# A change to a kernel

A Trainium2 kernel in raw Bass. Each change is traced through the code before it is run; then its result is given, and at the end why.

## The inputs

From the reference program:

~~~python
D_MODEL = 2048
BATCH = 1
SEQ = 256
DEPTH = 2
HEAD_DIM = 128
N_MIX_HEADS = D_MODEL // HEAD_DIM
N_ATTN_HEADS = 3 * N_MIX_HEADS // 4
N_SGU_GROUPS = N_MIX_HEADS - N_ATTN_HEADS
SGU_GROUP = HEAD_DIM
ATTN_WIDTH = N_ATTN_HEADS * HEAD_DIM
SGU_WIDTH = N_SGU_GROUPS * SGU_GROUP
MIX_IN = 3 * ATTN_WIDTH + 2 * SGU_WIDTH
CHUNK = 128
DILATED_BRANCHES = ((128, 1), (512, 4), (2048, 16))
BRANCH_BLOCK = 128
ROPE_THETA = 500000.0
ROPE_DIM = HEAD_DIM // 4
CONV_WIDTH = 3
D_FF = -(-8 * D_MODEL // (3 * 256)) * 256
N_EVEN = (DEPTH + 1) // 2
N_ODD = DEPTH // 2
EPS = 1e-6
kernel_name = "hybrid_dilated_attn_sgu_shortconv_adaln"
_drawn_inputs = setup_inputs
def setup_inputs(seed: int = 0) -> dict:
    key = jax.random.key(seed)
    ks = jax.random.split(key, 20)
    nrm = jax.random.normal
    f32 = jnp.float32
    d = D_MODEL
    x = nrm(ks[0], (BATCH, SEQ, d), f32)
    c = nrm(ks[1], (BATCH, d), f32)
    positions = (jnp.arange(SEQ, dtype=jnp.int32)[None, :]
                 + jax.random.randint(ks[2], (BATCH, 1), 0, 4096, dtype=jnp.int32))
    ada_w = nrm(ks[3], (DEPTH, d, 6 * d), f32) * (0.5 * d ** -0.5)
    ada_b = nrm(ks[4], (DEPTH, 6 * d), f32) * 0.02
    norm_mix = 1.0 + 0.02 * nrm(ks[5], (DEPTH, d), f32)
    norm_ffn = 1.0 + 0.02 * nrm(ks[6], (DEPTH, d), f32)
    ab_w_in = nrm(ks[7], (N_EVEN, d, MIX_IN), f32) * d ** -0.5
    sgu_w = nrm(ks[8], (N_EVEN, N_SGU_GROUPS, CHUNK, CHUNK), f32) * CHUNK ** -0.5
    sgu_b = 1.0 + 0.1 * nrm(ks[9], (N_EVEN, N_SGU_GROUPS, CHUNK), f32)
    ab_w_out = nrm(ks[10], (N_EVEN, ATTN_WIDTH + SGU_WIDTH, d), f32) * (ATTN_WIDTH + SGU_WIDTH) ** -0.5
    conv_w_in = nrm(ks[11], (N_ODD, d, 3 * d), f32) * d ** -0.5
    conv_w = nrm(ks[12], (N_ODD, CONV_WIDTH, d), f32) * CONV_WIDTH ** -0.5
    conv_w_out = nrm(ks[13], (N_ODD, d, d), f32) * d ** -0.5
    ffn_w_gate = nrm(ks[14], (DEPTH, d, D_FF), f32) * d ** -0.5
    ffn_w_up = nrm(ks[15], (DEPTH, d, D_FF), f32) * d ** -0.5
    ffn_w_down = nrm(ks[16], (DEPTH, D_FF, d), f32) * D_FF ** -0.5
    final_norm = 1.0 + 0.02 * nrm(ks[17], (d,), f32)
    return {"x": x, "c": c, "positions": positions, "ada_w": ada_w, "ada_b": ada_b,
            "norm_mix": norm_mix, "norm_ffn": norm_ffn, "ab_w_in": ab_w_in,
            "sgu_w": sgu_w, "sgu_b": sgu_b, "ab_w_out": ab_w_out,
            "conv_w_in": conv_w_in, "conv_w": conv_w, "conv_w_out": conv_w_out,
            "ffn_w_gate": ffn_w_gate, "ffn_w_up": ffn_w_up, "ffn_w_down": ffn_w_down,
            "final_norm": final_norm}
def setup_inputs(seed=0):
    import zlib
    import numpy as np
    out = dict(_drawn_inputs(seed))
    spreads = {}
    factors = {'norm_mix': 4.439, 'norm_ffn': 6.395, 'sgu_b': 4.6, 'final_norm': 2.832}
    for name, (base, spread) in spreads.items():
        noise = np.random.default_rng([zlib.crc32(name.encode()), seed]).standard_normal(out[name].shape)
        drawn = base * np.exp(spread * noise) if base else spread * noise
        out[name] = __import__('jax').numpy.asarray(drawn.astype(out[name].dtype))
    for name, factor in factors.items():
        out[name] = (out[name] * factor).astype(out[name].dtype)
    return out
~~~

## The kernel

This version passes the check below. Parts that the changes do not touch are left out, as marked.

~~~python
from contextlib import ExitStack
import numpy as np
import concourse.bass as bass
from concourse import mybir
F32 = mybir.dt.float32
F32R = mybir.dt.float32r
I32 = mybir.dt.int32
ALU = mybir.AluOpType
ACT = mybir.ActivationFunctionType
AX_X = mybir.AxisListType.X
P = 128
D = 2048
S = 256
KT = D // P
HEADS = 12
GROUPS = 4
D_FF = 5632
COLS = 512
SCALE = float(P) ** -0.5
EPS = 1e-6
ROPE_DIM = 32
HALF = ROPE_DIM // 2
ROPE_THETA = 500000.0
MASKED = -1e30
BRANCHES = ((128, 1), (512, 4), (2048, 16))
HALF_PI = float(np.pi / 2)
SIN_MAX = 3.1415925
TWO_PI_A = 6.28125
TWO_PI_B = round((2 * np.pi - TWO_PI_A) * 2**19) / 2**19
TWO_PI_C = 2 * np.pi - TWO_PI_A - TWO_PI_B
ROUND = 12582912.0
RAW = 8
HIGH = 6
ADA_SLOTS = 6
ADA_COLS = 1024
SH_M, SC_M, G_M, SH_F, SC_F, G_F = range(6)
U_IN, U_OUT, U_F0, U_CI, U_CO, U_F1, U_END = 0, 44, 60, 192, 240, 256, 388
PIECES = 2 * U_END
Q, K, V, SG_U, SG_V = (0, 1, 2), (3, 4, 5), (6, 7, 8), 9, 10
IN_ORDER = (0, 3, 6, 1, 4, 7, 2, 5, 8, 10, 9)
EARLY = 6
VISITS = ([(c, (0,)) for c in IN_ORDER]
          + [(c, (k,)) for k in (1, 2, 3) for c in IN_ORDER[:EARLY]]
          + [(c, (1, 2, 3)) for c in IN_ORDER[EARLY:]])
IN_UNITS = [(v, c, k) for v, (c, ks) in enumerate(VISITS) for k in ks]
LAST = {c: v for v, (c, ks) in enumerate(VISITS)}
UNIT_OF = {v: max(u for u, x in enumerate(IN_UNITS) if x[0] == v) for v in range(len(VISITS))}
VISIT_AT = {u: v for v, u in UNIT_OF.items()}
BEFORE = {v: w for v, (c, ks) in enumerate(VISITS) for w in range(v) if VISITS[w][0] == c}
SEEDED = [v for v in BEFORE if len(VISITS[v][1]) == 1]
KEPT = {c: n for n, c in enumerate((0, 3, 1, 4, 2, 5, 9, 10))}
FIRST_OF = {k: min(u for u, x in enumerate(IN_UNITS) if x[2] == k) for k in range(4)}
G_OUT = len(VISITS)
CHUNKS = 11
HALVES = (range(0, 6), range(6, 11))
FEED_UNITS = 12 * CHUNKS
F_VISITED = 4
F_UNITS = [(k, c, w) for k in range(4) for c in range(F_VISITED) for w in range(2)]
GROUP_UNITS = ([len(ks) for c, ks in VISITS] + 4 * [4] + len(F_UNITS) * [1] + (12 - 2 * F_VISITED) * [4] + 4 * [6]
# ... lines 60 to 62 left out
G_CI = G_F0 + 30 + 6 * F_VISITED
G_CO, G_F1 = G_CI + 12, G_CI + 16
GROUP_END = [sum(GROUP_UNITS[:g + 1]) - 1 for g in range(len(GROUP_UNITS))]
OUT_UNITS = ([(n, k) for ks in ((0, 1), (3, 2)) for n in range(2) for k in ks]
             + [(n, k) for n in range(2, 4) for k in range(4)])
OUT_LAST = {n: u for u, (n, k) in enumerate(OUT_UNITS)}
GROUP_END[G_OUT:G_OUT + 4] = [U_OUT + OUT_LAST[n] for n in range(4)]
CLOSING = {2 * u + 1: g for g, u in enumerate(GROUP_END)}
USED_TO = [0]
for _v in range(PIECES):
    USED_TO.append(USED_TO[-1] + (_v not in CLOSING))
def visited(f, c):
    return f == 0 and c < F_VISITED
def gate_group(f, c):
    if f:
        return G_F1 + 2 * c + (4 if c >= 6 else 0)
    if c < F_VISITED:
        return G_F0 + 6 * F_VISITED + 2 * c
    return G_F0 + 6 * F_VISITED + 2 * c + (4 if c >= 6 else 0)
def chunk_frames(f, half):
    at = [{}, {}, {}]
    for i, c in enumerate(half):
        first = 6 * F_VISITED + 2 * c
        for d, n in zip(at, (first, first + 1, first + 3) if visited(f, c) else (8 * i + 3, 8 * i + 7, 8 * i + 9)):
            d[n] = c
    return at
ADA = ([(0, SH_M, q) for q in range(4)] + [(0, G_M, n) for n in range(2)]
       + [(0, SH_F, q) for q in range(4)] + [(0, G_F, n) for n in range(2)]
       + [(1, w, n) for w in (SC_M, SH_M, SC_F, G_M, SH_F, G_F) for n in range(2)])
QUARTERS = 4
QUARTER_OF = {j: (k, q) for k, w in ((0, SH_M), (1, SH_F)) for q in range(4) for j in (ADA.index((0, w, q)),)}
GATES = ((0, G_M), (0, G_F), (1, G_M), (1, G_F))
OPS = [(j, k) for j in range(len(ADA)) for k in range(KT)]
ANGLES_AT, TRIG_AT = 3, 5
REDUCE_AT = {9: 1, 15: 2, 21: 3}
def is_row(j):
    return ADA[j][1] in (G_M, G_F)
def cols_done(layer, which, n):
    return COLS_BEFORE[ADA.index((layer, which, n)), 0] + 1
def rows_done(layer, which, n):
    return ROWS_BEFORE[ADA.index((layer, which, n)), 1] + 1
def norm_mod(k, layer, which, q):
    return cols_done(layer, which, q // 2 if k > 1 else q)
def norm_gain(k, q):
    return 8 + 2 * (k - 2) + q // 2 + 1 if k > 1 else 4 * k + q + 1
ADA_PACE = ((-1, KT), (8, 32), (20, 64), (U_F0 - 1, 130), (U_F0 + 17, 160), (U_F0 + 42, 192), (U_F1 + 14, 384), (U_END, 384))
def ada_to(u):
    for (u0, a0), (u1, a1) in zip(ADA_PACE, ADA_PACE[1:]):
        if u <= u1:
            return a0 + (a1 - a0) * (max(u, u0) - u0) // (u1 - u0)
SCORE_UNIT = (28, 29, 30, 33, 34, 35, 36, 37, 38, 39, 41, 42)
SCORE_AT = {u: n for n, u in enumerate(SCORE_UNIT)}
QK_TURNS = ((26, 0, 0, 0), (28, 0, 1, 0), (27, 0, 0, 1), (29, 0, 1, 1), (30, 1, 0, 0), (32, 1, 1, 0),
            (34, 1, 0, 1), (35, 1, 1, 1), (36, 2, 0, 0), (37, 2, 1, 0), (38, 2, 0, 1), (40, 2, 1, 1))
QK_TURNS = tuple(sorted(QK_TURNS))
QK_AT = {u: [b for b, q in enumerate(QK_TURNS) if q[0] == u] for u in range(46)}
QK_INDEX = {q[1:]: b for b, q in enumerate(QK_TURNS)}
BOUNDARY = [u + d for u in (U_F0, U_CI, U_F1) for d in (-2, -1, 0, 1)]
ADA_REDUCE = {}
for j in range(QUARTERS, len(ADA)):
    u = next(u for u in range(U_END) if ada_to(u) > OPS.index((j, KT - 1))) + 2
    free = [v for v in range(u, U_END) if v - 4 not in SCORE_UNIT and v not in BOUNDARY]
    ADA_REDUCE[j] = tuple(free[:2]) if is_row(j) else tuple(free[:1])
F_TURNS = {max(ADA_REDUCE[j][0], U_F0 + q + 1): q for j, (k, q) in QUARTER_OF.items() if k and q}
ADA_AT = {u: [(j, n) for j, at in ADA_REDUCE.items() for n, v in enumerate(at) if v == u] for u in range(U_END)}
REDUCED = [(q, 0) for q in range(QUARTERS)] + [r for u in range(U_END) for r in ADA_AT[u]]
RED_INDEX = {r: n for n, r in enumerate(REDUCED)}
ROWS_BEFORE = {r: sum(is_row(j) for j, n in REDUCED[:i]) for i, r in enumerate(REDUCED)}
COLS_BEFORE = {r: i - ROWS_BEFORE[r] for i, r in enumerate(REDUCED)}
RES = ([(G_OUT + n, n, t, n == 3) for n in range(4) for t in range(2)]
# ... lines 133 to 137 left out
RES_GATE = ((0, G_M), (0, G_F), (0, G_F), (1, G_M), (1, G_F), (1, G_F))
R_OUT, R_F0, R_CO, R_F1 = 0, 8, 24, 32
BY_VE = [sum(r[3] for r in RES[:i]) for i in range(len(RES) + 1)]
BY_POOL = [i - BY_VE[i] for i in range(len(RES) + 1)]
NORM_RES = (None, R_OUT, R_F0 + 8, R_CO, R_F1 + 8)
NORM_OF = {r: k for k in range(1, 5) for r in range(NORM_RES[k], NORM_RES[k] + 8)}
SCALED_VE = [(1, 0), (1, 1)] + [(k, i) for k in (2, 3) for i in (0, 2)]
SCALED_SA = [(k, i) for k in range(4) for i in range(8) if (k, i) not in SCALED_VE]
TURN_BANKS = ((4, 5, 6), (4, 5, 6), (4, 5, 6), (4, 5, 6))
TURNS = 2 * [[(t, q) for q in range(4) for t in range(2)]] + 3 * [((0, 0), (0, 1), (1, 0), (1, 1), (0, 2), (1, 2), (0, 3), (1, 3))]
def reduced_by(u):
    done = [is_row(j) for v in range(u + 1) for j, n in ADA_AT[v]]
    return sum(done), len(done) - sum(done)
def heads_by(u):
    return sum(v + 4 <= u for v in SCORE_UNIT)
def acc_bank(g, t):
    return 2 * (g % 2) + t
def mod_column(layer, which, n):
    return 6 * KT * layer + KT * which + n
def decoder_kernel(nc, x_in, c_col, pos, ada_w, ada_b, g_mix, g_ffn, w_in, sgu_w, sgu_b, w_out,
                   conv_in, conv_w, conv_out, ff_gate, ff_up, ff_down, g_fin, freq_in, ident_in,
                   mask_in, out):
    with ExitStack() as ctx:
        def sb(name, shape, dt=F32):
            return ctx.enter_context(nc.sbuf_tensor(name, shape, dt))
        def sems(names):
            return [ctx.enter_context(nc.semaphore(n)) for n in names.split()]
        ARENA = 68
        sb("arena", [P, ARENA * 256])
        base = nc.sbuf_base - ARENA * 1024
        def at(name, kb, shape, dt=F32):
            return nc.alloc_sbuf_tensor_at(name, [P, *shape], dt, offset=base + kb * 1024)
# ... lines 170 to 195 left out
        final = nc.alloc_sbuf_tensor_at("final", [P, 8, COLS], F32, offset=nc.sbuf_base - KT * 2 * S * 4)
        raw = sb("raw", [P, RAW, 2, COLS])
        wlo = nc.alloc_sbuf_tensor_at("wlo", [P, RAW, 2, COLS], F32R, offset=nc.sbuf_base - RAW * 2 * COLS * 4)
        whi = [sb(f"whi{s}", [P, 2, COLS], F32R) for s in range(HIGH)]
        ada = sb("ada", [P, ADA_SLOTS, ADA_COLS])
        acc = sb("acc", [P, 2, ADA_COLS])
        grow = sb("grow", [P, D])
        tmp = sb("tmp", [P, 2, COLS])
        junk = sb("junk", [P, COLS], mybir.dt.bfloat16)
        warm = sb("warm", [P, 4])
        mod = sb("mod", [P, 12 * KT])
        adab = sb("adab", [P, 12 * KT])
        gain = sb("gain", [P, 4, KT])
        gsc = sb("gsc", [P, KT])
        cact = sb("cact", [P, KT])
        cwt = sb("cwt", [P, 3, KT])
        eps = sb("eps", [P, 2])
        ones = sb("ones", [P, P])
        ident = sb("ident", [P, P])
        sgub = sb("sgub", [P, GROUPS])
        freq = sb("freq", [P, HALF])
        posi = sb("posi", [P, 2], I32)
        posf = sb("posf", [P, 2])
        ang, turns, angc = (sb(n, [P, 2, HALF]) for n in ("ang", "turns", "angc"))
        cosf = sb("cosf", [P, 2, ROPE_DIM])
        sinf = sb("sinf", [P, 2, ROPE_DIM])
        ss = sb("ss", [P, 2, 4])
        ms, std, rstd = (sb(n, [P, 2]) for n in ("ms", "std", "rstd"))
        mx, nmx, den, rden = (sb(n, [P, HEADS, 2]) for n in ("mx", "nmx", "den", "rden"))
        ps = ctx.enter_context(nc.psum_tensor("ps", [P, 8, COLS], F32))
        Q_BANK, S_BANK, P_BANK, O_BANK, ADA_BANK = 4, 5, 6, 7, 7
# ... lines 227 to 230 left out
        hi_ready, lo_ready, piece_used = sems("hi_ready lo_ready piece_used")
        acc_done = sems("acc_done0 acc_done1")
        acc_free = sems("acc_free0 acc_free1 acc_free2 acc_free3")
        ada_step, ada_init, red_done, mod_done, row_done = sems("ada_step ada_init red_done mod_done row_done")
        pool_const, tril_ready, cact_ready, ang_step, trig_ready = sems(
            "pool_const tril_ready cact_ready ang_step trig_ready")
        x_pool, x_ve, sq_done, ms_ready, std_ready, rstd_ready, gsc_ready = sems(
            "x_pool x_ve sq_done ms_ready std_ready rstd_ready gsc_ready")
        xn_ready, turned, hf_ready, hf_ve, h_hi, h_ready = sems("xn_ready turned hf_ready hf_ve h_hi h_ready")
        rope_step, rope_ready, qk_turned, qk_copied = sems("rope_step rope_ready qk_turned qk_copied")
        sc_done, sc_used, mx_done, nmx_ready, e_done, rden_done, p_ready = sems(
            "sc_done sc_used mx_done nmx_ready e_done rden_done p_ready")
        pt_done, pt_copied, o_done, o_hi, o_ready = sems("pt_done pt_copied o_done o_hi o_ready")
        seeded, = sems("seeded")
        gelu_ready, mix_done, gated_ready, sg_turned, sg_hi, sg_ready = sems(
            "gelu_ready mix_done gated_ready sg_turned sg_hi sg_ready")
        y_turned, tap0, tap1, conv_ready = sems("y_turned tap0 tap1 conv_ready")
        gb_turned, cv_ready, cv_hi, cv_done = sems("gb_turned cv_ready cv_hi cv_done")
        act_turned, act_hi, act_ready = sems("act_turned act_hi act_ready")
        gained, out_ready, out_act = sems("gained out_ready out_act")
        N_CONST = 10
        def consumed(engine, v):
            if v in CLOSING:
                engine.wait_ge(acc_done[1], CLOSING[v] + 1)
            else:
                engine.wait_ge(piece_used, USED_TO[v + 1])
        def summed(engine, a):
            j, k = OPS[a]
            engine.wait_ge(ada_step, KT * j + k + 1)
        def scaled(engine, k, i):
            if (k, i) in SCALED_VE:
                engine.wait_ge(hf_ve, 4 * SCALED_VE.index((k, i)) + 4)
            else:
                engine.wait_ge(hf_ready, 4 * SCALED_SA.index((k, i)) + 4)
        def columns_of(v, j):
            layer, which, n = ADA[j]
            if j in QUARTER_OF:
                return v[:, :].rearrange("p (w f) -> p w f", f=KT)[:, which:which + 2, 4 * n:4 * n + 4]
            col = mod_column(layer, which, 8 * n)
            return v[:, col:col + 8]
        def kept_of(c, t):
            return kept[:, KEPT[c], t, :] if c in KEPT else vtok[:, t, COLS * (c - 6):COLS * (c - 5)]
        def fkept_of(c, w):
            return fkept[:, 2 * (2 - c) + w] if c < 3 else fkept3[:, w]
        def whole(engine, c):
            for t in range(2):
                freed(engine, LAST[c], t)
        def freed(engine, g, t):
            engine.wait_ge(acc_free[acc_bank(g, t)], g // 2 + 1)
        def rows(w):
            return w.rearrange("(t p) n -> p t n", p=P)
        def layer_rows(w):
            return w.rearrange("l (t p) n -> l p t n", p=P)
        ada_v, gate_v, up_v, down_v = (layer_rows(w) for w in (ada_w, ff_gate, ff_up, ff_down))
        w_in_v, w_out_v, conv_in_v, conv_out_v = (rows(w) for w in (w_in, w_out, conv_in, conv_out))
        def piece_of(v, k, n):
            return v[:, 2 * k:2 * k + 2, COLS * n:COLS * n + COLS]
# ... lines 288 to 322 left out
            def load_piece(v):
                if v >= RAW:
                    consumed(sp, v - RAW)
                sp.dma_start(raw[:, v % RAW], next(where)).then_inc(raw_loaded[v % RAW], 16)
# ... lines 327 to 364 left out
        def _(pool):
            def rope(i, kind):
# ... lines 367 to 377 left out
                pool.wait_ge(rope_step, 3 * n + 3)
                nc.gpsimd.tensor_tensor(zz, ra[:, :, :, :], rb[:, :, :, :], ALU.add).then_inc(rope_ready, 1)
                pool.wait_ge(rope_ready, n + 1)
            def residual(r):
                g, n, t, on_ve = RES[r]
                freed(pool, g, t)
                xs = x[:, t, COLS * n:COLS * n + COLS]
                nc.gpsimd.tensor_tensor(xs, xs, tmp[:, r % 2, :], ALU.add).then_inc(x_pool, 1)
            nc.gpsimd.memset(ones[:, :], 1.0).then_inc(pool_const, 1)
            nc.gpsimd.memset(eps[:, :], EPS).then_inc(pool_const, 1)
            pool.wait_ge(const_loaded, 16 * N_CONST)
            nc.gpsimd.affine_select(out=wst[:, :, :], in_=wst[:, :, :], compare_op=ALU.is_ge, fill=0.0, base=0,
# ... lines 390 to 403 left out
        def _(sa):
            def hi_piece(v):
                if v >= HIGH:
                    consumed(sa, v - HIGH)
                sa.wait_ge(raw_loaded[v % RAW], 16 * (v // RAW + 1))
                nc.scalar.activation(whi[v % HIGH][:, :, :], raw[:, v % RAW], ACT.Copy).then_inc(hi_ready, 1)
            def hi_next(u, half):
                if 2 * (u + 2) + half < PIECES:
                    hi_piece(2 * (u + 2) + half)
            def keep_row(u):
                for j, n in ADA_AT[u]:
                    if is_row(j):
                        half = ADA[j][2]
                        gate = GATES.index(ADA[j][:2])
                        if gate:
                            g = RES[(R_OUT, R_F0 + 8, R_CO)[gate - 1] + 7][0]
                            freed(sa, g, 1)
                        sa.wait_ge(red_done, RED_INDEX[j, n] + 1)
                        col = ADA_COLS * half + COLS * n
                        nc.scalar.activation(grow[:, col:col + COLS], ps[:, ADA_BANK, :], ACT.Copy).then_inc(row_done, 1)
            def evict(dst, g, t, func=ACT.Copy):
                sa.wait_ge(acc_done[t], g + 1)
                nc.scalar.activation(dst, ps[:, acc_bank(g, t), :], func).then_inc(acc_free[acc_bank(g, t)], 1)
            def seed(src, g, t, before):
                freed(sa, before, t)
                freed(sa, g - 2, t)
                nc.scalar.activation(ps[:, acc_bank(g, t), :], src, ACT.Copy).then_inc(seeded, 1)
            def square_of(s, n, t):
                if s:
                    sa.wait_ge(sq_done, s)
                nc.scalar.activation(junk[:, :], x[:, t, COLS * n:COLS * n + COLS], ACT.Square,
                                     accum_out=ss[:, t, n:n + 1]).then_inc(sq_done, 1)
            def square(r):
                g, n, t, on_ve = RES[r]
                if on_ve:
                    sa.wait_ge(x_ve, BY_VE[r + 1])
                else:
                    sa.wait_ge(x_pool, BY_POOL[r + 1])
                square_of(8 * NORM_OF[r] + r % 8, n, t)
            def norm_std(k, t):
                sa.wait_ge(ms_ready, 2 * k + t + 1)
                nc.scalar.activation(std[:, t:t + 1], ms[:, t:t + 1], ACT.Sqrt, bias=eps[:, 0:1], scale=1.0 / D)\
                    .then_inc(std_ready, 1)
            def norm_xn(k, i):
                t, q = TURNS[k][i]
                sa.wait_ge(rstd_ready, 2 * k + t + 1)
                if i >= 3:
                    sa.wait_ge(turned, 8 * k + i - 2)
                nc.scalar.activation(xns[k][:, i % 3, :], x[:, t, COLS * q:COLS * q + COLS], ACT.Identity,
                                     scale=rstd[:, t:t + 1]).then_inc(xn_ready, 1)
            def norm_scaled(k, i, layer, sh):
                t, q = TURNS[k][i]
                sa.wait_ge(turned, 8 * k + i + 1)
                sa.wait_ge(gsc_ready, norm_gain(k, q))
                sa.wait_ge(mod_done, norm_mod(k, layer, sh, q))
                if 8 * k + i >= 3:
                    sa.wait_ge(h_ready, 8 * k + i - 2)
                for m in range(4):
                    f = 4 * q + m
                    col = mod_column(layer, sh, f)
                    nc.scalar.activation(hfs[k][:, i % 3, P * m:P * m + P], ps[:, TURN_BANKS[k][i % len(TURN_BANKS[k])], P * m:P * m + P], ACT.Identity,
                                         bias=mod[:, col:col + 1], scale=gsc[:, f:f + 1]).then_inc(hf_ready, 1)
            def norm_hi(k, i):
                t, q = TURNS[k][i]
                scaled(sa, k, i)
                nc.scalar.activation(h[:, 4 * q:4 * q + 4, P * t:P * t + P],
                                     hfs[k][:, i % 3, :].rearrange("p (m t) -> p m t", m=4), ACT.Copy).then_inc(h_hi, 1)
            def head_hi(n):
                m = SCORE_AT.get(n - 4)
                if m is not None:
                    sa.wait_ge(o_done, m + 1)
                    nc.scalar.activation(mixed[:, m, 0:S], ps[:, O_BANK, 0:S], ACT.Copy).then_inc(o_hi, 1)
            def norm_quarter(q):
                for i in (2 * q, 2 * q + 1):
                    norm_scaled(0, i, 0, SH_M)
                    norm_hi(0, i)
                for i in (2 * q + 3, 2 * q + 4):
                    if i < 8:
                        norm_xn(0, i)
            def keep_visit(v, t):
                if v not in BEFORE or v in SEEDED:
                    evict(kept_of(VISITS[v][0], t), v, t)
                if v + 2 < G_OUT and v + 2 in SEEDED:
                    seed(kept_of(VISITS[v + 2][0], t), v + 2, t, BEFORE[v + 2])
# ... lines 488 to 569 left out
                                r = (R_F0, R_F1)[f] + 8 + 2 * ((n - nu) // nd - 1)
                                square(r)
                                square(r + 1)
                    u += nu + 4 * nd
            sa.wait_ge(c_loaded, 16)
            nc.scalar.activation(cact[:, :], cact[:, :], ACT.Silu).then_inc(cact_ready, 1)
            for dst, src in ((freq[:, :], freq_in), (posi[:, :], pos), (adab[:, :], ada_b), (gain[:, 0:2, :], g_mix),
                             (gain[:, 2:4, :], g_ffn), (cwt[:, :, :], conv_w), (ident[:, :], ident_in),
                             (mask[:, :], mask_in), (wst[:, :, :], sgu_w), (sgub[:, :], sgu_b)):
                sa.dma_start(dst, src).then_inc(const_loaded, 16)
            sa.wait_ge(pool_const, 2)
            sa.wait_ge(x_loaded, 16)
            for n in range(4):
# ... lines 583 to 593 left out
            for n in range(46):
# ... lines 595 to 617 left out
                for b in QK_AT[n]:
# ... lines 619 to 622 left out
                    nc.scalar.activation(qkT[:, kind, 2 * p:2 * p + 2, :],
                                         ps[:, Q_BANK, :].rearrange("p (h t) -> p h t", h=2), ACT.Copy).then_inc(qk_copied, 1)
                m = SCORE_AT.get(n - 2)
                if m is not None:
                    sa.wait_ge(pt_done, m + 1)
                    if m >= 2:
                        sa.wait_ge(o_done, m - 1)
                    nc.scalar.activation(probT[:, m % 2, :], ps[:, P_BANK, 0:3 * P], ACT.Copy).then_inc(pt_copied, 1)
                head_hi(n)
                m = SCORE_AT.get(n)
# ... lines 633 to 637 left out
                if n == 45:
                    for p in range(2):
                        sa.wait_ge(sg_turned, p + 1)
                        nc.scalar.activation(mixed[:, HEADS + 2 * p:HEADS + 2 * p + 2, 0:S],
                                             ps[:, 6 - p, :].rearrange("p (g t) -> p g t", g=2), ACT.Copy).then_inc(sg_hi, 1)
                if n in REDUCE_AT:
                    norm_quarter(REDUCE_AT[n])
# ... lines 645 to 706 left out
        def _(ve):
            def lo_piece(v):
                ve.wait_ge(hi_ready, v + 1)
                nc.vector.tensor_tensor(wlo[:, v % RAW], raw[:, v % RAW], whi[v % HIGH][:, :, :].bitcast(F32),
                                        ALU.subtract).then_inc(lo_ready, 1)
            def lo_next(u, half):
                if 2 * (u + 2) + half < PIECES:
                    lo_piece(2 * (u + 2) + half)
            def ada_op(a):
                j, k = OPS[a]
                layer, which, n = ADA[j]
                to, src, c = acc[:, j % 2, :], ada[:, a % ADA_SLOTS, :], cact[:, k:k + 1]
                if k == 0 and j >= 2:
                    ve.wait_ge(red_done, RED_INDEX[j - 2, int(is_row(j - 2))] + 1)
                if k == 0 and is_row(j):
                    col = mod_column(layer, which, 8 * n)
                    nc.vector.tensor_tensor(to.rearrange("p (m q) -> p m q", m=8),
                                            ident[:, :].unsqueeze(1).to_broadcast([P, 8, P]),
                                            adab[:, col:col + 8].unsqueeze(2).to_broadcast([P, 8, P]), ALU.mult)\
                        .then_inc(ada_init, 1)
                    ve.wait_ge(ada_init, sum(is_row(i) for i in range(j)) + 1)
                ve.wait_ge(ada_loaded[a % ADA_SLOTS], 16 * (a // ADA_SLOTS + 1))
                if k == 0 and not is_row(j):
                    nc.vector.tensor_scalar(to, src, c, None, ALU.mult).then_inc(ada_step, 1)
                else:
                    if k:
                        ve.wait_ge(ada_step, KT * j + k)
                    nc.vector.scalar_tensor_tensor(out=to, in0=src, scalar=c, in1=to, op0=ALU.mult, op1=ALU.add)\
                        .then_inc(ada_step, 1)
            def ada_ops(u):
                for a in range(ada_to(u - 1), ada_to(u)):
                    ada_op(a)
            def keep_cols(j):
                ve.wait_ge(red_done, RED_INDEX[j, 0] + 1)
                of = ps[:, ADA_BANK, COLS - 8:COLS]
                if j in QUARTER_OF:
                    of = of.rearrange("p (w f) -> p w f", w=2)
                nc.vector.tensor_tensor(columns_of(mod, j), of, columns_of(adab, j), ALU.add).then_inc(mod_done, 1)
            def keep_mod(u):
                for j, n in ADA_AT[u]:
                    if not is_row(j):
                        keep_cols(j)
                        if j in QUARTER_OF:
                            quarter_gain(j)
            def quarter_gain(j):
                k, q = QUARTER_OF[j]
                col = mod_column(0, ADA[j][1] + 1, 4 * q)
                ve.wait_ge(mod_done, cols_done(*ADA[j]))
                nc.vector.scalar_tensor_tensor(out=gsc[:, 4 * q:4 * q + 4], in0=mod[:, col:col + 4], scalar=1.0,
                                               in1=gain[:, 2 * k, 4 * q:4 * q + 4], op0=ALU.add, op1=ALU.mult)\
                    .then_inc(gsc_ready, 1)
            def scale_gain(layer, sc, n, of):
                ve.wait_ge(mod_done, cols_done(layer, sc, n))
                col = mod_column(layer, sc, 8 * n)
                nc.vector.scalar_tensor_tensor(out=gsc[:, 8 * n:8 * n + 8], in0=mod[:, col:col + 8], scalar=1.0,
                                               in1=gain[:, of, 8 * n:8 * n + 8], op0=ALU.add, op1=ALU.mult)\
                    .then_inc(gsc_ready, 1)
            def mean(k, t):
                ve.wait_ge(sq_done, 8 * k + 6 + t + 1)
                nc.vector.tensor_reduce(ms[:, t:t + 1], ss[:, t, :], AX_X, ALU.add).then_inc(ms_ready, 1)
            def inverse(k, t):
                ve.wait_ge(std_ready, 2 * k + t + 1)
                nc.vector.reciprocal(rstd[:, t:t + 1], std[:, t:t + 1]).then_inc(rstd_ready, 1)
            def norm_lo(k, i):
                t, q = TURNS[k][i]
                hi = h[:, 4 * q:4 * q + 4, P * t:P * t + P]
                src = hfs[k][:, i % 3, :].rearrange("p (m t) -> p m t", m=4)
                if k:
                    scaled(ve, k, i)
                    nc.vector.tensor_copy(hi, src).then_inc(h_hi, 1)
                ve.wait_ge(h_hi, 8 * k + i + 1)
                nc.vector.tensor_tensor(h[:, 4 * q:4 * q + 4, S + P * t:S + P * t + P], src, hi.bitcast(F32),
                                        ALU.subtract).then_inc(h_ready, 1)
            def norm_scaled(k, i, layer, sh):
                t, q = TURNS[k][i]
                ve.wait_ge(turned, 8 * k + i + 1)
                ve.wait_ge(gsc_ready, norm_gain(k, q))
                ve.wait_ge(mod_done, norm_mod(k, layer, sh, q))
                for m in range(4):
                    f = 4 * q + m
                    col = mod_column(layer, sh, f)
                    nc.vector.tensor_scalar(hfs[k][:, i % 3, P * m:P * m + P],
                                            ps[:, TURN_BANKS[k][i % len(TURN_BANKS[k])], P * m:P * m + P],
                                            gsc[:, f:f + 1], mod[:, col:col + 1], ALU.mult, ALU.add).then_inc(hf_ve, 1)
            def norm(k, layer, sh, of, u):
                scale_gain(layer, sh + 1, 0, of)
                scale_gain(layer, sh + 1, 1, of)
# ... lines 794 to 821 left out
            def residual(r):
                g, n, t, on_ve = RES[r]
                layer, which = RES_GATE[r // 8]
                ve.wait_ge(acc_done[t], g + 1)
                ve.wait_ge(row_done, rows_done(layer, which, n // 2))
                if r >= 2 and RES[r - 2][3]:
                    ve.wait_ge(x_ve, BY_VE[r - 1])
# ... lines 829 to 832 left out
                if on_ve:
                    freed(ve, g, t)
                    ve.wait_ge(x_pool, BY_POOL[r])
                    xs = x[:, t, COLS * n:COLS * n + COLS]
                    nc.vector.tensor_tensor(xs, xs, tmp[:, r % 2, :], ALU.add).then_inc(x_ve, 1)
            def norm_first(u):
                lo_next(u - 2, 0)
# ... lines 840 to 893 left out
            def head_lo(n):
                m = SCORE_AT.get(n - 4)
                if m is not None:
                    ve.wait_ge(o_hi, m + 1)
                    nc.vector.tensor_tensor(mixed[:, m, S:2 * S], ps[:, O_BANK, 0:S], mixed[:, m, 0:S].bitcast(F32),
                                            ALU.subtract).then_inc(o_ready, 1)
            def add_visit(v):
                for t in range(2):
                    of = kept_of(VISITS[v][0], t)
                    ve.wait_ge(acc_done[t], v + 1)
                    freed(ve, BEFORE[v], t)
                    nc.vector.tensor_tensor(of, ps[:, acc_bank(v, t), :], of, ALU.add).then_inc(acc_free[acc_bank(v, t)], 1)
            def angle(n, ins):
                ins.then_inc(ang_step, 1)
                ve.wait_ge(ang_step, n)
# ... lines 909 to 939 left out
            for n in range(46):
# ... lines 941 to 975 left out
                if n == 45:
                    for p in range(2):
                        k = HEADS + 2 * p
                        ve.wait_ge(sg_hi, p + 1)
                        nc.vector.tensor_tensor(mixed[:, k:k + 2, S:2 * S],
                                                ps[:, 6 - p, :].rearrange("p (g t) -> p g t", g=2),
                                                mixed[:, k:k + 2, 0:S].bitcast(F32), ALU.subtract).then_inc(sg_ready, 1)
                keep_mod(n)
                ada_ops(n)
# ... lines 985 to 1059 left out
            def store(t, n):
                to, r = final[:, 4 * t + n, :], rstd[:, t:t + 1]
                if n < 3:
                    ve.wait_ge(gained, 3 * t + n + 1)
                    nc.vector.tensor_scalar(to, to, r, None, ALU.mult).then_inc(out_ready, 1)
                else:
                    nc.vector.scalar_tensor_tensor(out=to, in0=x[:, t, COLS * n:COLS * n + COLS], scalar=r,
                                                   in1=gfin[:, COLS * n:COLS * n + COLS], op0=ALU.mult, op1=ALU.mult)\
                        .then_inc(out_ready, 1)
# ... lines 1069 to 1081 left out
        def _(pe):
            def half_unit(u, g, t, first, last, of, k0, half):
                v = 2 * u + half
                on = g in SEEDED
# ... lines 1086 to 1096 left out
                if last and half == 1:
                    ins.then_inc(acc_done[t], 1)
                elif t == 1:
                    ins.then_inc(piece_used, 1)
            def begin(g, t):
                if g in SEEDED:
                    pe.wait_ge(seeded, 2 * SEEDED.index(g) + t + 1)
                elif g >= 2:
                    freed(pe, g - 2, t)
            def unit(u, g, n, nu, of, ready=None, value=None, k0=None):
                for half in range(2):
                    for t in range(2):
                        if n == 0 and half == 0:
                            begin(g, t)
                        if ready is not None and half == 0:
                            pe.wait_ge(ready, value(t))
                        half_unit(u, g, t, n == 0 and g not in SEEDED, n == nu - 1, of, 4 * n if k0 is None else k0, half)
            def tokens_unit(u, g, t, n, nu, of, k0=None, between=None):
                if n == 0:
                    begin(g, t)
                for half in range(2):
                    half_unit(u, g, t, n == 0, n == nu - 1, of, 4 * n if k0 is None else k0, half)
                    if half == 0 and between is not None:
                        norm_turn(*between)
            def last_units(u, g, nu, of, k=None):
                for t in range(2):
                    for d in range(2):
                        tokens_unit(u + d, g, t, nu - 2 + d, nu, of, None, (k, 0) if k and t and d else None)
            def ready_sums(j, n):
                summed(pe, OPS.index((j, KT - 1)))
                if COLS_BEFORE[j, n]:
                    pe.wait_ge(mod_done, COLS_BEFORE[j, n])
                if ROWS_BEFORE[j, n]:
                    pe.wait_ge(row_done, ROWS_BEFORE[j, n])
                return acc[:, j % 2, :]
            def reduce_cols(j):
                sums = ready_sums(j, 0)
                for n in range(8):
                    ins = nc.tensor.matmul(ps[:, ADA_BANK, COLS - 8 + n:COLS - 7 + n], sums[:, P * n:P * n + P],
                                           ones[:, 0:1], start=True, stop=True)
                ins.then_inc(red_done, 1)
            def reduce_row(j, n):
                sums = ready_sums(j, n)
                nc.tensor.matmul(ps[:, ADA_BANK, :], ones[:, :], sums[:, COLS * n:COLS * n + COLS],
                                 start=True, stop=True).then_inc(red_done, 1)
            def reduce_ada(u):
                for j, n in ADA_AT[u]:
                    if heads_by(u):
                        pe.wait_ge(o_ready, min(HEADS, heads_by(u)))
                    if is_row(j):
                        reduce_row(j, n)
                    else:
                        reduce_cols(j)
            def turn(to, src):
                return nc.tensor.transpose(to, src, ident[:, :])
            def norm_turn(k, i):
                pe.wait_ge(xn_ready, 8 * k + i + 1)
                banks = TURN_BANKS[k]
                if i >= len(banks):
                    scaled(pe, k, i - len(banks))
                for m in range(4):
                    ins = turn(ps[:, banks[i % len(banks)], P * m:P * m + P], xns[k][:, i % 3, P * m:P * m + P])
                ins.then_inc(turned, 1)
            def norm_units(k, u, g):
                norm_turn(k, 1)
# ... lines 1162 to 1176 left out
            def feed(f, u0):
                u = u0
                for half in HALVES:
                    nd, nu = len(half), 8 * len(half)
                    silu_at, prod_at, turn_at = chunk_frames(f, half)
                    for n in range(nu + 4 * nd):
# ... lines 1183 to 1207 left out
                        if f == 0 or u + n >= u0 + 4:
# ... lines 1209 to 1211 left out
                            if n in turn_at:
                                c = turn_at[n]
                                for t in range(2):
# ... lines 1215 to 1218 left out
                                    for m in range(4):
                                        ins = turn(ps[:, 4 + t, P * m:P * m + P], prod[:, t, P * m:P * m + P])
                                    ins.then_inc(act_turned, 1)
                            reduce_ada(u + n)
                    u += nu + 4 * nd
            def out_unit(n):
                m, k = OUT_UNITS[n]
                ks = [q for i, q in OUT_UNITS if i == m]
                ready, value = None, HEADS
                if m == 0:
                    ready = sg_ready if k == 3 else o_ready
                    value = 2 if k == 3 else 4 * k + 4
                unit(U_OUT + n, G_OUT + m, ks.index(k), 4, mixed, ready, lambda t: value, 4 * k)
            def heads_out(n):
                m = SCORE_AT.get(n - 4)
                if m is not None:
# ... lines 1235 to 1238 left out
                    if rows:
                        pe.wait_ge(row_done, rows)
                    pe.wait_ge(mod_done, QUARTERS + cols)
                    whole(pe, V[m // 4])
                    nc.tensor.matmul(ps[:, O_BANK, 0:S], vtok[:, 0, P * m:P * m + P], probT[:, m % 2, 0:S],
                                     start=True, stop=False)
                    nc.tensor.matmul(ps[:, O_BANK, P:S], vtok[:, 1, P * m:P * m + P], probT[:, m % 2, S:3 * P],
                                     start=False, stop=True).then_inc(o_done, 1)
            pe.wait_ge(pool_const, 2)
            pe.wait_ge(const_loaded, 16 * N_CONST)
            norm_turn(0, 0)
            reduce_cols(0)
            norm_turn(0, 1)
            for n in range(46):
# ... lines 1253 to 1263 left out
                for b in QK_AT[n]:
# ... lines 1265 to 1270 left out
                    for m in range(2):
                        for t in range(2):
                            col = P * (2 * p + m)
                            ins = turn(ps[:, Q_BANK, S * m + P * t:S * m + P * t + P], kept[:, KEPT[(Q, K)[kind][i]], t, col:col + P])
                    ins.then_inc(qk_turned, 1)
                m = SCORE_AT.get(n)
                if m is not None:
# ... lines 1278 to 1285 left out
                if m is not None:
# ... lines 1287 to 1289 left out
                    for q in range(3):
                        ins = turn(ps[:, P_BANK, P * q:P * q + P], prob[:, m % 2, P * q:P * q + P])
                    ins.then_inc(pt_done, 1)
                heads_out(n)
                if n == 44:
                    pe.wait_ge(tril_ready, 1)
                    pe.wait_ge(sc_used, HEADS)
                    pe.wait_ge(qk_copied, len(QK_TURNS))
                    pe.wait_ge(gelu_ready, 1)
                    for t in range(2):
# ... lines 1300 to 1365 left out
def mask_constant():
    dist = np.arange(S)[:, None] - np.arange(S)[None, :]
    count = sum((dist >= 0) & (dist % d == 0) & (dist // d <= w // d) for w, d in BRANCHES)
    m = np.where(count > 0, np.log(np.maximum(count, 1)), MASKED).astype(np.float32)
    return np.concatenate([m[:P, :P], m[P:]], axis=1)
def rope_constant():
    freq = (np.float32(ROPE_THETA) ** (-np.arange(0, ROPE_DIM, 2, dtype=np.float32) / np.float32(ROPE_DIM)))
    return np.broadcast_to(freq.astype(np.float32), (P, HALF))
def kernel(**inputs):
# ... lines 1375 to 1377 left out
    def columns(v):
        return np.moveaxis(v.reshape(*v.shape[:-1], -1, P), -1, 0)
# ... lines 1380 to 1404 left out
    aps = {k: nc.dram_tensor(k, v.shape, mybir.dt.from_np(v.dtype), kind="ExternalInput").ap()
           for k, v in arrays.items()}
    out = nc.dram_tensor("out", (S, D), F32, kind="ExternalOutput").ap()
# ... lines 1408 to 1411 left out
~~~

## The check

Each version is built for the chip and then run in the instruction-level simulator with its race detector on. The run must end, and the outputs must be finite and agree with the reference within bounds. A version can fail by a data race, a semaphore race, a deadlock, NaN or inf, wrong values, a read of memory that it has not written, or a refusal by the build. The simulator fills memory that was never written with NaN and refuses most reads of bytes that still belong to an earlier tile. The race detector takes semaphore waits and drains, with what follows from them, as order. Queue order serves between TensorE's matmuls and transposes, except in the row-tile case below; on another engine it does not order a compute instruction's write after an earlier compute instruction's read, whatever the distance. It also counts as data races, when nothing orders them, two engines on one PSUM bank and 32-partition quadrant, reads included; two matmuls from different row tiles of one tiling mode into one bank and quadrant; and two Pool instructions in which different Q7 cores both read or both write the same 16 partitions, the cores being counted from each operand's start partition. A wait on an engine's compute instruction covers its earlier compute instructions. Most reads of SBUF or PSUM bytes last written under another tensor's name are refused, padding included.

## Change 1, to the kernel above

~~~diff
--- before.py
+++ after.py
@@ -97,8 +97,11 @@
 REDUCE_AT = {9: 1, 15: 2, 21: 3}
 def is_row(j):
     return ADA[j][1] in (G_M, G_F)
+def halves(j):
+    return 1 if j in QUARTER_OF else 2
 def cols_done(layer, which, n):
-    return COLS_BEFORE[ADA.index((layer, which, n)), 0] + 1
+    j = ADA.index((layer, which, n))
+    return COLS_BEFORE[j, halves(j) - 1] + 1
 def rows_done(layer, which, n):
     return ROWS_BEFORE[ADA.index((layer, which, n)), 1] + 1
 def norm_mod(k, layer, which, q):
@@ -121,8 +124,8 @@
 ADA_REDUCE = {}
 for j in range(QUARTERS, len(ADA)):
     u = next(u for u in range(U_END) if ada_to(u) > OPS.index((j, KT - 1))) + 2
-    free = [v for v in range(u, U_END) if v - 4 not in SCORE_UNIT and v not in BOUNDARY]
-    ADA_REDUCE[j] = tuple(free[:2]) if is_row(j) else tuple(free[:1])
+    free = [v for v in range(u, U_END) if v - 4 not in SCORE_UNIT and v not in BOUNDARY and not (is_row(j) and v - 4 in BOUNDARY)]
+    ADA_REDUCE[j] = tuple(free[:halves(j)])
 F_TURNS = {max(ADA_REDUCE[j][0], U_F0 + q + 1): q for j, (k, q) in QUARTER_OF.items() if k and q}
 ADA_AT = {u: [(j, n) for j, at in ADA_REDUCE.items() for n, v in enumerate(at) if v == u] for u in range(U_END)}
 REDUCED = [(q, 0) for q in range(QUARTERS)] + [r for u in range(U_END) for r in ADA_AT[u]]
@@ -199,7 +202,9 @@
         whi = [sb(f"whi{s}", [P, 2, COLS], F32R) for s in range(HIGH)]
         ada = sb("ada", [P, ADA_SLOTS, ADA_COLS])
         acc = sb("acc", [P, 2, ADA_COLS])
+        acc_low = nc.alloc_sbuf_tensor_at("acc_low", [P, 2, ADA_COLS], F32R, offset=nc.sbuf_base - 2 * ADA_COLS * 4)
         grow = sb("grow", [P, D])
+        grow_high = nc.alloc_sbuf_tensor_at("grow_high", [P, D], F32R, offset=nc.sbuf_base - D * 4)
         tmp = sb("tmp", [P, 2, COLS])
         junk = sb("junk", [P, COLS], mybir.dt.bfloat16)
         warm = sb("warm", [P, 4])
@@ -210,13 +215,15 @@
         cact = sb("cact", [P, KT])
         cwt = sb("cwt", [P, 3, KT])
         eps = sb("eps", [P, 2])
-        ones = sb("ones", [P, P])
+        ones_r = sb("ones_r", [P, P], F32R)
+        ones = nc.alloc_sbuf_tensor_at("ones", [P, P], F32, offset=nc.sbuf_base - P * 4)
         ident = sb("ident", [P, P])
         sgub = sb("sgub", [P, GROUPS])
         freq = sb("freq", [P, HALF])
         posi = sb("posi", [P, 2], I32)
         posf = sb("posf", [P, 2])
         ang, turns, angc = (sb(n, [P, 2, HALF]) for n in ("ang", "turns", "angc"))
+        csum = nc.alloc_sbuf_tensor_at("csum", [P, 4], F32, offset=nc.sbuf_base - 2 * HALF * 4)
         cosf = sb("cosf", [P, 2, ROPE_DIM])
         sinf = sb("sinf", [P, 2, ROPE_DIM])
         ss = sb("ss", [P, 2, 4])
@@ -234,6 +241,7 @@
         ada_step, ada_init, red_done, mod_done, row_done = sems("ada_step ada_init red_done mod_done row_done")
         pool_const, tril_ready, cact_ready, ang_step, trig_ready = sems(
             "pool_const tril_ready cact_ready ang_step trig_ready")
+        ones_ready, row_hi, row_lo = sems("ones_ready row_hi row_lo")
         x_pool, x_ve, sq_done, ms_ready, std_ready, rstd_ready, gsc_ready = sems(
             "x_pool x_ve sq_done ms_ready std_ready rstd_ready gsc_ready")
         xn_ready, turned, hf_ready, hf_ve, h_hi, h_ready = sems("xn_ready turned hf_ready hf_ve h_hi h_ready")
@@ -241,7 +249,7 @@
         sc_done, sc_used, mx_done, nmx_ready, e_done, rden_done, p_ready = sems(
             "sc_done sc_used mx_done nmx_ready e_done rden_done p_ready")
         pt_done, pt_copied, o_done, o_hi, o_ready = sems("pt_done pt_copied o_done o_hi o_ready")
-        seeded, = sems("seeded")
+        seeded, cols_summed = sems("seeded cols_summed")
         gelu_ready, mix_done, gated_ready, sg_turned, sg_hi, sg_ready = sems(
             "gelu_ready mix_done gated_ready sg_turned sg_hi sg_ready")
         y_turned, tap0, tap1, conv_ready = sems("y_turned tap0 tap1 conv_ready")
@@ -264,10 +272,14 @@
                 engine.wait_ge(hf_ready, 4 * SCALED_SA.index((k, i)) + 4)
         def columns_of(v, j):
             layer, which, n = ADA[j]
-            if j in QUARTER_OF:
-                return v[:, :].rearrange("p (w f) -> p w f", f=KT)[:, which:which + 2, 4 * n:4 * n + 4]
-            col = mod_column(layer, which, 8 * n)
-            return v[:, col:col + 8]
+            return v[:, :].rearrange("p (w f) -> p w f", f=KT)[:, which:which + 2, 4 * n:4 * n + 4]
+        def half_columns(v, j, n):
+            layer, which, q = ADA[j]
+            col = mod_column(layer, which, 8 * q + 4 * n)
+            return v[:, col:col + 4]
+        def row_columns(j, n):
+            first = ADA_COLS * ADA[j][2] + COLS * n
+            return slice(first, first + COLS)
         def kept_of(c, t):
             return kept[:, KEPT[c], t, :] if c in KEPT else vtok[:, t, COLS * (c - 6):COLS * (c - 5)]
         def fkept_of(c, w):
@@ -408,19 +420,25 @@
                 sa.wait_ge(raw_loaded[v % RAW], 16 * (v // RAW + 1))
                 nc.scalar.activation(whi[v % HIGH][:, :, :], raw[:, v % RAW], ACT.Copy).then_inc(hi_ready, 1)
             def hi_next(u, half):
+                if half:
+                    row_high_part(u)
                 if 2 * (u + 2) + half < PIECES:
                     hi_piece(2 * (u + 2) + half)
-            def keep_row(u):
-                for j, n in ADA_AT[u]:
+            def row_high_part(u):
+                for j, n in ADA_AT.get(u + 1, ()):
                     if is_row(j):
-                        half = ADA[j][2]
                         gate = GATES.index(ADA[j][:2])
                         if gate:
                             g = RES[(R_OUT, R_F0 + 8, R_CO)[gate - 1] + 7][0]
                             freed(sa, g, 1)
+                        summed(sa, OPS.index((j, KT - 1)))
+                        nc.scalar.activation(grow_high[:, row_columns(j, n)], acc[:, j % 2, COLS * n:COLS * n + COLS],
+                                             ACT.Copy).then_inc(row_hi, 1)
+            def keep_row(u):
+                for j, n in ADA_AT[u]:
+                    if is_row(j):
                         sa.wait_ge(red_done, RED_INDEX[j, n] + 1)
-                        col = ADA_COLS * half + COLS * n
-                        nc.scalar.activation(grow[:, col:col + COLS], ps[:, ADA_BANK, :], ACT.Copy).then_inc(row_done, 1)
+                        nc.scalar.activation(grow[:, row_columns(j, n)], ps[:, ADA_BANK, :], ACT.Copy).then_inc(row_done, 1)
             def evict(dst, g, t, func=ACT.Copy):
                 sa.wait_ge(acc_done[t], g + 1)
                 nc.scalar.activation(dst, ps[:, acc_bank(g, t), :], func).then_inc(acc_free[acc_bank(g, t)], 1)
@@ -573,6 +591,8 @@
                     u += nu + 4 * nd
             sa.wait_ge(c_loaded, 16)
             nc.scalar.activation(cact[:, :], cact[:, :], ACT.Silu).then_inc(cact_ready, 1)
+            sa.wait_ge(pool_const, 1)
+            nc.scalar.activation(ones_r[:, :], ones[:, :], ACT.Copy).then_inc(ones_ready, 1)
             for dst, src in ((freq[:, :], freq_in), (posi[:, :], pos), (adab[:, :], ada_b), (gain[:, 0:2, :], g_mix),
                              (gain[:, 2:4, :], g_ffn), (cwt[:, :, :], conv_w), (ident[:, :], ident_in),
                              (mask[:, :], mask_in), (wst[:, :, :], sgu_w), (sgub[:, :], sgu_b)):
@@ -710,6 +730,8 @@
                 nc.vector.tensor_tensor(wlo[:, v % RAW], raw[:, v % RAW], whi[v % HIGH][:, :, :].bitcast(F32),
                                         ALU.subtract).then_inc(lo_ready, 1)
             def lo_next(u, half):
+                if half:
+                    row_low_part(u)
                 if 2 * (u + 2) + half < PIECES:
                     lo_piece(2 * (u + 2) + half)
             def ada_op(a):
@@ -717,7 +739,7 @@
                 layer, which, n = ADA[j]
                 to, src, c = acc[:, j % 2, :], ada[:, a % ADA_SLOTS, :], cact[:, k:k + 1]
                 if k == 0 and j >= 2:
-                    ve.wait_ge(red_done, RED_INDEX[j - 2, int(is_row(j - 2))] + 1)
+                    ve.wait_ge(red_done, RED_INDEX[j - 2, halves(j - 2) - 1] + 1)
                 if k == 0 and is_row(j):
                     col = mod_column(layer, which, 8 * n)
                     nc.vector.tensor_tensor(to.rearrange("p (m q) -> p m q", m=8),
@@ -736,18 +758,32 @@
             def ada_ops(u):
                 for a in range(ada_to(u - 1), ada_to(u)):
                     ada_op(a)
+            def row_low_part(u):
+                for j, n in ADA_AT.get(u + 1, ()):
+                    if is_row(j):
+                        ve.wait_ge(row_hi, ROWS_BEFORE[j, n] + 1)
+                        nc.vector.tensor_tensor(acc_low[:, j % 2, COLS * n:COLS * n + COLS],
+                                                acc[:, j % 2, COLS * n:COLS * n + COLS], grow_high[:, row_columns(j, n)].bitcast(F32),
+                                                ALU.subtract).then_inc(row_lo, 1)
             def keep_cols(j):
                 ve.wait_ge(red_done, RED_INDEX[j, 0] + 1)
-                of = ps[:, ADA_BANK, COLS - 8:COLS]
-                if j in QUARTER_OF:
-                    of = of.rearrange("p (w f) -> p w f", w=2)
+                of = ps[:, ADA_BANK, COLS - 8:COLS].rearrange("p (w f) -> p w f", w=2)
                 nc.vector.tensor_tensor(columns_of(mod, j), of, columns_of(adab, j), ALU.add).then_inc(mod_done, 1)
+            def keep_turned(j, n):
+                ve.wait_ge(red_done, RED_INDEX[j, n] + 1)
+                nc.vector.tensor_reduce(csum[:, :], ps[:, ADA_BANK, :].rearrange("p (m q) -> p m q", m=4), AX_X, ALU.add)\
+                    .then_inc(cols_summed, 1)
+                ve.wait_ge(cols_summed, COLS_BEFORE[j, n] - len(QUARTER_OF) + 1)
+                nc.vector.tensor_tensor(half_columns(mod, j, n), csum[:, :], half_columns(adab, j, n), ALU.add)\
+                    .then_inc(mod_done, 1)
+                ve.wait_ge(mod_done, COLS_BEFORE[j, n] + 1)
             def keep_mod(u):
                 for j, n in ADA_AT[u]:
-                    if not is_row(j):
+                    if j in QUARTER_OF:
                         keep_cols(j)
-                        if j in QUARTER_OF:
-                            quarter_gain(j)
+                        quarter_gain(j)
+                    elif not is_row(j):
+                        keep_turned(j, n)
             def quarter_gain(j):
                 k, q = QUARTER_OF[j]
                 col = mod_column(0, ADA[j][1] + 1, 4 * q)
@@ -1130,23 +1166,35 @@
                     pe.wait_ge(row_done, ROWS_BEFORE[j, n])
                 return acc[:, j % 2, :]
             def reduce_cols(j):
+                pe.wait_ge(ones_ready, 1)
                 sums = ready_sums(j, 0)
                 for n in range(8):
                     ins = nc.tensor.matmul(ps[:, ADA_BANK, COLS - 8 + n:COLS - 7 + n], sums[:, P * n:P * n + P],
-                                           ones[:, 0:1], start=True, stop=True)
+                                           ones_r[:, 0:1].bitcast(F32), start=True, stop=True)
+                ins.then_inc(red_done, 1)
+            def turn_cols(j, n):
+                sums = ready_sums(j, n)
+                for m in range(4):
+                    col = COLS * n + P * m
+                    ins = turn(ps[:, ADA_BANK, P * m:P * m + P], sums[:, col:col + P])
                 ins.then_inc(red_done, 1)
             def reduce_row(j, n):
-                sums = ready_sums(j, n)
-                nc.tensor.matmul(ps[:, ADA_BANK, :], ones[:, :], sums[:, COLS * n:COLS * n + COLS],
-                                 start=True, stop=True).then_inc(red_done, 1)
+                ready_sums(j, n)
+                pe.wait_ge(ones_ready, 1)
+                pe.wait_ge(row_lo, ROWS_BEFORE[j, n] + 1)
+                nc.tensor.matmul(ps[:, ADA_BANK, :], ones_r[:, :], grow_high[:, row_columns(j, n)], start=True, stop=False)
+                nc.tensor.matmul(ps[:, ADA_BANK, :], ones_r[:, :], acc_low[:, j % 2, COLS * n:COLS * n + COLS],
+                                 start=False, stop=True).then_inc(red_done, 1)
             def reduce_ada(u):
                 for j, n in ADA_AT[u]:
                     if heads_by(u):
                         pe.wait_ge(o_ready, min(HEADS, heads_by(u)))
                     if is_row(j):
                         reduce_row(j, n)
+                    elif j in QUARTER_OF:
+                        reduce_cols(j)
                     else:
-                        reduce_cols(j)
+                        turn_cols(j, n)
             def turn(to, src):
                 return nc.tensor.transpose(to, src, ident[:, :])
             def norm_turn(k, i):
~~~

### Trace

1. Hunks in order.
- `halves(j)` is 1 for quarters, else 2; `cols_done` takes the last half's index.
- `ADA_REDUCE` gives layer-1 columns two turns, and keeps rows off `v - 4 in BOUNDARY`.
- `acc_low` lies over `acc`, `grow_high` over `grow`, `ones` over the new `ones_r`, `csum` over the head of `angc`.
- Semaphores `ones_ready`, `row_hi`, `row_lo`, `cols_summed` are new.
- `half_columns` and `row_columns` are index helpers.
- Scalar: `row_high_part` in `hi_next(u, 1)`, the `freed` wait moved into it from `keep_row`, and the `ones_r` copy.
- Vector: `row_low_part` in `lo_next(u, 1)`, the reuse wait by `halves`, and `keep_turned` with `tensor_reduce`.
- Tensor: `turn_cols` (four transposes into bank 7); `reduce_row` becomes two F32R matmuls.

2. Do the overlays line up? `acc` is 2*1024*4 = 8192 bytes, and the offset subtracts `2 * ADA_COLS * 4` right after it. `grow` is 8192, and `D * 4` is 8192. `ones_r` is 512, and `P * 4` is 512. `angc` is 2*16*4 = 128, and `2 * HALF * 4` is 128, so `csum` takes its first 16 bytes. SBUF does not grow.

3. `ones`. Pool's memset writes it under `ones`; Scalar waits `pool_const, 1`, reads `ones` and writes `ones_r` over the same bytes. The printed later readers use `ones_r`, one through `.bitcast(F32)`, and both printed Tensor users wait `ones_ready, 1`. Could startup cycle? Pool's two memsets precede its wait on `const_loaded`, and Scalar issues those DMAs after the copy. Scalar depends only on Pool's first memset, so no cycle.

4. Turn schedule by hand.
- j=4: `ada_to(30)` = 81 > 79, so v starts at 32. 32, 33 and 34 fall to score units 28, 29, 30; turns are 35, 36.
- j=5: u=39; turns 44 and 47.
- j=10: u=90, turns 92, 93. j=11: u=102, turns 104, 105.
- j=12 (first two-turn column): op 207, u=116, turns 118, 119. j=13: 132, 133. j=14: 146, 147. j=15: 160, 161. j=16: 174, 175. j=17: 188, 189, just short of boundary 190.
- j=18: 202, 203. j=19: 216, 217. j=20: 230, 231. j=21: 244, 245.
- j=22: u=256; 258 to 261 are excluded through `v - 4`, so 262, 263. j=23: u=270, turns 272, 273.
Layer-1 mix columns end at 161 before unit 192, and FFN columns at 245 before 256. The last row lands at 273, before the first F1 down units near 304.

5. Reuse of `acc`. j=14 starts at op 224, in unit 131 (`ada_to(131)` = 225). It waits `RED_INDEX[12, 1] + 1`, the turn of unit 119. j=6 starts near unit 39 and waits j=4's turn of 36. j=23's first op waits j=21's second turn at 245; ops from 368 come after unit 256. No op waits for a turn that sits behind it.

6. Row data path, j=4, n=0. In `hi_next(34, 1)` Scalar waits `summed` (ada_step 80, complete by Vector's unit 30), then writes `grow_high`, `row_hi` = 1. Vector waits `ROWS_BEFORE + 1` = 1, reads `acc` and `grow_high`, writes `acc_low` in place elementwise, `row_lo` = 1. Tensor waits `row_lo, 1` and runs start/stop matmuls. Scalar waits `red_done`, then writes `grow` over `grow_high`. Can that write race Vector's read of `grow_high`? Tensor waited `row_lo` before raising `red_done`, so the read is covered.

7. Names. For n=1, Scalar reads `acc` columns 512 to 1023; the earlier `acc_low` write covered columns 0 to 511, so those bytes still carry `acc`. The next owner j+2 first writes the whole slot under `acc`, after `red_done` of the second half. The residual reads `grow` only after `row_done`, when the bytes were rewritten under `grow`. Nothing is read under a stale name here.

8. Gate waits moved one unit earlier. Gate 1 needs group `G_OUT + 3`, awaited from unit 91; gate 2 needs the last F0 group, closing near 192 and awaited at 201; gate 3 needs the CO group, closing near 256 and awaited at 261. Does Vector hold the release behind its own `row_hi` wait? The releasing residuals belong to units well before those, though `residual`'s lines are partly left out. The printed exclusion of `v - 4 in BOUNDARY` keeps v at or past u+6, clear of the norm's reordered pieces. `lo_next(u - 2, 0)` has half 0 and does not trigger. The calls with half 1 inside `norm_first`, `norm` and `feed` are left out.

9. `turn_cols` arithmetic. A transpose puts column p of a 128-block on partition p; summing 128 free elements gives the partition sum that the ones matmul gave. Half n holds blocks 4n to 4n+3, and `half_columns` starts at `8 * q + 4 * n`. They match. One PSUM input, a 3-D pattern and an fp32 output of four are legal operands for Vector. Bank 7 is 512 fp32, exactly four 128-blocks.

10. Bank 7 ordering. `ready_sums(j, 1)` waits `mod_done >= COLS_BEFORE[j, 1]`, raised by the add that itself waited `cols_summed`, so the `tensor_reduce` read is over before the next transposes. The transposes now fill the bank where the old columns used 8 words; the Trainium skill's PSUM page says a `first_mm` write clears bits over the whole 2 KiB bank anyway, and row reductions already filled the bank in feed and conv units. `reduce_ada` still waits `o_ready` for heads.

11. Counts. For (12, 0), `COLS_BEFORE` = 8 and `len(QUARTER_OF)` = 8, so `cols_summed` waits 1; for (21, 1) it is 8 + 15 - 8 + 1 = 16, for 16 turns in all. `mod_done` rises once per turn and `cols_done(1, SC_M, 0)` is 10. Consistent.

12. `csum` hazards. Read after write: the `cols_summed` wait, needed because the Vector page says the DRAIN does not make a same-engine read safe. Write after read: the closing `mod_done` wait in `keep_turned`. Against `angc`: `angles` is partly left out, but its units are 3 to 5 and `csum` is first written at 118, behind `red_done` waits that follow Scalar's later `qk_copied` and head copies.

13. F32R. Both matmul operands are F32R tensors written by engines as F32R, as `whi` and `wlo` are. Ones are exact, and high plus low restores nearly fp32 precision. `reduce_cols` keeps fp32 on both sides through the bitcast.

14. Weighing: no printed line leaves a fault. The riskiest access is Scalar's `grow_high` write over `grow`, closed by `freed(sa, g, 1)` before it and, for the rewrite, `red_done` behind `row_lo`. What remains is the unseen placing of `hi_next` and `lo_next` around norms. The forecast is a pass.

Verdict before the run: it passes the check (chance of passing: 83 in 100).

### Result

The version passed the check. It also gave the right result on a Trainium2 chip.

## Why change 1 passed

A near version read memory that it had not written, or went out of bounds:

~~~text
RuntimeError: Attempt to read data for sbuf tensor ones_79 (id: 60) accessed memory that's potentially conflicting with
  - ones_r (line 165, 
~~~

From that version to this one:

~~~diff
--- before.py
+++ after.py
@@ -1167,8 +1167,9 @@
                 return acc[:, j % 2, :]
             def reduce_cols(j):
+                pe.wait_ge(ones_ready, 1)
                 sums = ready_sums(j, 0)
                 for n in range(8):
                     ins = nc.tensor.matmul(ps[:, ADA_BANK, COLS - 8 + n:COLS - 7 + n], sums[:, P * n:P * n + P],
-                                           ones[:, 0:1], start=True, stop=True)
+                                           ones_r[:, 0:1].bitcast(F32), start=True, stop=True)
                 ins.then_inc(red_done, 1)
             def turn_cols(j, n):
~~~

The riskiest place is the bytes shared by `ones` and `ones_r`. Pool's `memset(ones[:, :], 1.0)` writes them as `ones`. Scalar's `activation(ones_r[:, :], ones[:, :], ACT.Copy)` rewrites them in place as `ones_r`. From then on a read named `ones` is refused. The rule comes from the check: most reads of bytes last written under another tensor's name are refused.

`reduce_cols` keeps to it with `pe.wait_ge(ones_ready, 1)` and the operand `ones_r[:, 0:1].bitcast(F32)`: the wait puts the read after the rewrite, and the bitcast keeps the current owner's name with an fp32 operand.

The near version has neither; its matmul reads `ones[:, 0:1]`. Its message says a read of `ones_79` accessed memory potentially conflicting with `ones_r`, which is that operand against Scalar's copy. Likely the first such read is `reduce_cols(0)`, since the message does not name the reader. Both names hold 1.0 there, so harm to a chip's values is unlikely; not run.

`reduce_row` follows the same rule through `ones_r[:, :]` and its own `ones_ready` wait. `grow_high` and `acc_low` are closed likewise: `grow` is rewritten under its own name before `row_done`, and `acc` by the next owner's first op.

The trace in hindsight. The forecast was right. Step 3 decided it: it followed the bytes from `ones` to `ones_r` and found both printed Tensor readers behind `ones_ready` and under the new name. Step 14 then ranked the `grow_high` write as riskiest, while the near version broke on `ones`.

Step 4 is false in one number: "`ada_to(30)` = 81 > 79". It is 64 + 66 * 10 // 39 = 80; the start at 32 and turns 35, 36 stand. The other turns recount correctly, as do the 16 column turns and `cols_done(1, SC_M, 0)` = 10.

Step 8 rested on left-out calls of `hi_next` and `lo_next`, and step 12 on the left-out `angles` users of `angc`. The pass settles both for the checker's run.

To carry over. When a change lays a second tensor name over bytes already in use and rewrites them in place, check that every later reader, until the bytes are rewritten under the old name, uses the new name (a bitcast where the old dtype is needed) and waits for the rewrite.
